# A change to a kernel

A Trainium2 kernel in Tile. Each change is traced through the code before it is run; then its result is given, and at the end why.

## The inputs

From the reference program:

~~~python
D_MODEL = 1024
BATCH = 1
SEQ = 256
DEPTH = 2
D_MIX = 2 * D_MODEL
ATTN_HEAD_DIM = 128
N_ATTN_HEADS = D_MODEL // ATTN_HEAD_DIM
D_ATTN = N_ATTN_HEADS * ATTN_HEAD_DIM
MOBA_BLOCK = 256
MOBA_TOPK = 3
Q_BLOCK = 128
SSD_HEAD_DIM = 64
D_SSD = D_MIX - D_ATTN
N_SSD_HEADS = D_SSD // SSD_HEAD_DIM
SSD_GROUPS = 2
SSD_STATE = 128
SSD_CONV = 4
SSD_CHUNK = 256
D_CONV_CH = D_SSD + 2 * SSD_GROUPS * SSD_STATE
D_IN_PROJ = 4 * D_ATTN + D_SSD + D_CONV_CH + N_SSD_HEADS
SEQ_ALIGN = 256
EPS = 1e-6
kernel_name = "hymba_moba_ssd_hybrid"
_drawn_inputs = setup_inputs
def setup_inputs(seed: int = 0) -> dict:
    key = jax.random.key(seed)
    ks = jax.random.split(key, 13)
    f32 = jnp.float32
    x = jax.random.normal(ks[0], (BATCH, SEQ, D_MODEL), f32)
    ln_w = 1.0 + 0.01 * jax.random.normal(ks[1], (DEPTH, D_MODEL), f32)
    w_in = jax.random.normal(ks[2], (DEPTH, D_MODEL, D_IN_PROJ), f32) * D_MODEL ** -0.5
    q_norm_w = 1.0 + 0.01 * jax.random.normal(ks[3], (DEPTH, ATTN_HEAD_DIM), f32)
    k_norm_w = 1.0 + 0.01 * jax.random.normal(ks[4], (DEPTH, ATTN_HEAD_DIM), f32)
    conv_w = jax.random.normal(ks[5], (DEPTH, SSD_CONV, D_CONV_CH), f32) * SSD_CONV ** -0.5
    conv_b = 0.01 * jax.random.normal(ks[6], (DEPTH, D_CONV_CH), f32)
    dt0 = jnp.exp(jax.random.uniform(ks[7], (DEPTH, N_SSD_HEADS), f32,
                                     minval=float(np.log(1e-3)), maxval=float(np.log(1e-1))))
    dt_bias = dt0 + jnp.log(-jnp.expm1(-dt0))
    a_log = jnp.log(jax.random.uniform(ks[8], (DEPTH, N_SSD_HEADS), f32, minval=1.0, maxval=16.0))
    d_skip = 1.0 + 0.01 * jax.random.normal(ks[9], (DEPTH, N_SSD_HEADS), f32)
    ssd_norm_w = 1.0 + 0.01 * jax.random.normal(ks[10], (DEPTH, D_SSD), f32)
    w_out = jax.random.normal(ks[11], (DEPTH, D_MIX, D_MODEL), f32) * D_MIX ** -0.5
    return {"x": x, "ln_w": ln_w, "w_in": w_in, "q_norm_w": q_norm_w, "k_norm_w": k_norm_w,
            "conv_w": conv_w, "conv_b": conv_b, "dt_bias": dt_bias, "a_log": a_log,
            "d_skip": d_skip, "ssd_norm_w": ssd_norm_w, "w_out": w_out}
def setup_inputs(seed=0):
    import zlib
    import numpy as np
    out = dict(_drawn_inputs(seed))
    spreads = {}
    factors = {'ln_w': 4.343,
     'q_norm_w': 8.0,
     'k_norm_w': 8.0,
     'conv_b': 4.821,
     'd_skip': 8.0,
     'ssd_norm_w': 6.874}
    for name, (base, spread) in spreads.items():
        noise = np.random.default_rng([zlib.crc32(name.encode()), seed]).standard_normal(out[name].shape)
        drawn = base * np.exp(spread * noise) if base else spread * noise
        out[name] = __import__('jax').numpy.asarray(drawn.astype(out[name].dtype))
    for name, factor in factors.items():
        out[name] = (out[name] * factor).astype(out[name].dtype)
    return out
~~~

## The kernel

This version passes the check below.

~~~python
from contextlib import ExitStack
import numpy as np
import concourse.bass as bass
import concourse.tile as tile
from concourse import mybir
from concourse._compat import with_exitstack
F32 = mybir.dt.float32
F32R = mybir.dt.float32r
AF = mybir.ActivationFunctionType
ALU = mybir.AluOpType
AX = mybir.AxisListType
P = 128
S = 256
D = 1024
KT = D // P
NL = 2
NH = 8
NS = 16
NG = 2
EPS = 1e-6
NEG = -1.0e36
C_QN, C_KN, C_CW, C_CB, C_SW, C_DS, C_LN, C_DTB, C_AL = 0, 1, 2, 50, 62, 70, 78, 86, 102
NPAR = 118
V_W = (348, 348, 344)
CHUNKS = [(n, 0, 8, 512) for n in ("q0", "k0")]
CHUNKS += [("v%d" % i, 0, 8, V_W[i]) for i in range(3)]
CHUNKS += [(n, 0, 8, 512) for n in ("q1", "k1", "x2", "x0", "x1", "g0", "g1", "z0", "z1")]
CHUNKS += [("oa%d" % i, 0, 8, 512) for i in range(2)]
CHUNKS += [("ob%d" % i, 8, 2, 512) for i in range(2)]
CHUNKS += [("oc%d" % i, 10, 6, 512) for i in range(2)]
KR = 2
KS = 2
NB = 8
def w_size():
    return NL * sum(P * k * w for _, _, k, w in CHUNKS)
class Weights:
    def __init__(self, nc, raw_pool, wh_pool, wl_pool, w):
        self.nc, self.w = nc, w
        self.raw_pool, self.wh_pool, self.wl_pool = raw_pool, wh_pool, wl_pool
        self.loads, self.subs, self.index = [], [], {}
        off = 0
        for l in range(NL):
            for name, _, kt, wd in CHUNKS:
                self.index[(l, name)] = len(self.subs)
                for r in range(kt // KR):
                    for s in range(KR // KS):
                        self.subs.append((len(self.loads), s, wd))
                    self.loads.append((off, wd))
                    off += P * KR * wd
        self.nload = 0
        self.raw = {}
        self.parts = {}
        self.done = [False] * len(self.subs)
        self.freed = 0
        self.prepped = 0
    def load(self, upto):
        while self.nload <= min(upto, len(self.loads) - 1):
            off, wd = self.loads[self.nload]
            n = KR * wd
            t = self.raw_pool.tile([P, KR, 512], F32, tag="raw", name=f"raw{self.nload}")
            src = self.w[off:off + P * n].rearrange("(p k n) -> p k n", p=P, k=KR)
            self.nc.sync.dma_start(t[:, :, :wd], src)
            self.raw[self.nload] = t
            self.nload += 1
    def pump(self, upto=None):
        nc = self.nc
        upto = len(self.subs) if upto is None else upto
        while self.prepped < upto and self.prepped - self.freed < NB:
            i = self.prepped
            li, s, wd = self.subs[i]
            self.load(li + (RAWB - 1 if s == 0 else RAWB - 1))
            src = self.raw[li][:, s * KS:(s + 1) * KS, :wd]
            h = self.wh_pool.tile([P, KS, 512], F32R, tag="wh", name=f"wh{i}")
            lo = self.wl_pool.tile([P, KS, 512], F32R, tag="wl", name=f"wl{i}")
            nc.scalar.copy(h[:, :, :wd], src)
            sub = nc.gpsimd if i in ON_POOL else nc.vector
            sub.tensor_tensor(lo[:, :, :wd], src, h[:, :, :wd].bitcast(F32), ALU.subtract)
            self.parts[i] = (h, lo)
            if s == KR // KS - 1:
                del self.raw[li]
            self.prepped += 1
    def free(self, i):
        self.done[i] = True
        while self.freed < len(self.subs) and self.done[self.freed]:
            self.parts.pop(self.freed, None)
            self.freed += 1
RAWB = 4
WARM = 10
ON_POOL = (0, 4)
URGENT = 400
@with_exitstack
def hybrid_kernel(ctx: ExitStack, tc: tile.TileContext, x, par, w, out):
    nc = tc.nc
    act, dve, pool, pe = nc.scalar, nc.vector, nc.gpsimd, nc.tensor
    const = ctx.enter_context(tc.tile_pool(name="const", bufs=1))
    keep = ctx.enter_context(tc.tile_pool(name="keep", bufs=1))
    tmp = ctx.enter_context(tc.tile_pool(name="tmp", bufs=2))
    small = ctx.enter_context(tc.tile_pool(name="small", bufs=4))
    raw_pool = ctx.enter_context(tc.tile_pool(name="raw_pool", bufs=RAWB))
    wh_pool = ctx.enter_context(tc.tile_pool(name="wh_pool", bufs=NB))
    wl_pool = ctx.enter_context(tc.tile_pool(name="wl_pool", bufs=NB))
    dram = ctx.enter_context(tc.tile_pool(name="dram", bufs=2, space=bass.MemoryType.DRAM))
    ps_p = ctx.enter_context(tc.tile_pool(name="ps_p", bufs=4, space=bass.MemoryType.PSUM))
    ps_s = ctx.enter_context(tc.tile_pool(name="ps_s", bufs=4, space=bass.MemoryType.PSUM))
    def bank(name):
        return ps_s.tile([P, 512], F32, tag="ps_s", name=name)
    ws = Weights(nc, raw_pool, wh_pool, wl_pool, w)
    x_sb = [keep.tile([P, D], F32, tag=f"x{t}", name=f"x{t}") for t in range(2)]
    nc.sync.dma_start(x_sb[0][:, :512], x[0:P, :512])
    nc.sync.dma_start(x_sb[0][:, 512:], x[0:P, 512:])
    par_sb = const.tile([P, NL * NPAR], F32, name="par_sb")
    ws.load(0)
    nc.sync.dma_start(par_sb, par)
    ws.load(1)
    nc.sync.dma_start(x_sb[1], x[P:2 * P, :])
    ones = const.tile([P, P], F32, name="ones")
    dve.memset(ones, 1.0)
    warm = ps_s.tile([P, 512], F32, tag="ps_s", name="warm")
    for i in range(WARM):
        pe.matmul(warm[:, 0:P], ones, ones, start=(i == 0), stop=(i == WARM - 1))
    io = tmp.tile([P, 512], F32, tag="th", name="io")
    pool.iota(io, pattern=[[1, 512]], base=-256, channel_multiplier=-1,
              allow_small_or_imprecise_dtypes=True)
    ident = const.tile([P, P], F32, name="ident")
    dve.tensor_scalar(ident, io[:, 256:384], 0.0, None, ALU.is_equal)
    tri = const.tile([P, 384], F32, name="tri")
    dve.tensor_scalar(tri, io[:, 128:512], 0.0, None, ALU.is_ge)
    base = const.tile([P, 384], F32, name="base")
    dve.tensor_scalar(base[:, 0:128], io[:, 256:384], 0.0, NEG, ALU.is_gt, ALU.mult)
    dve.tensor_scalar(base[:, 128:384], io[:, 128:384], 0.0, NEG, ALU.is_gt, ALU.mult)
    dve.tensor_tensor(base[:, 0:128], base[:, 0:128], io[:, 256:384], ALU.add)
    dve.tensor_tensor(base[:, 128:384], base[:, 128:384], io[:, 128:384], ALU.add)
    mhalf = const.tile([P, 8], F32, name="mhalf")
    dve.memset(mhalf, -0.5)
    def rpow(o, i):
        n = i.shape[-1]
        pool.tensor_tensor(o, i, mhalf[:, :n], ALU.pow)
    def split(h, l, src):
        act.copy(h, src)
        dve.tensor_tensor(l, src, h.bitcast(F32), ALU.subtract)
    tasks = []
    now = [0]
    def resume(g):
        d = next(g, None)
        if d is not None:
            tasks.append((now[0] + d, g))
    def tick():
        now[0] += 1
        due = [z for z in tasks if z[0] <= now[0]]
        tasks[:] = [z for z in tasks if z[0] > now[0]]
        for _, g in due:
            resume(g)
    def drain():
        while tasks:
            tick()
    def mm_tokens(L, name, t, lh, ll, ps, start, stop, last, cols=None):
        i0 = ws.index[(L, name)]
        k0, kt, wd = next((k, n, c) for nm, k, n, c in CHUNKS if nm == name)
        ts = slice(t * P, (t + 1) * P)
        cs = slice(*(cols or (0, wd)))
        for s in range(kt // KS):
            ws.pump()
            wh, wl = ws.parts[i0 + s]
            for kk in range(KS):
                kl = k0 % KT + s * KS + kk
                first = start and s == 0 and kk == 0
                final = stop and s * KS + kk == kt - 1
                pe.matmul(ps[:, cs], lh[:, kl, ts], wh[:, kk, cs], start=first, stop=False)
                pe.matmul(ps[:, cs], ll[:, kl, ts], wh[:, kk, cs], start=False, stop=False)
                pe.matmul(ps[:, cs], lh[:, kl, ts], wl[:, kk, cs], start=False, stop=final)
            if last:
                ws.free(i0 + s)
            tick()
    def mm_pair(L, name, pr, lh, ll, ps, last):
        i0 = ws.index[(L, name)]
        for s in range(KT // KS):
            ws.pump()
            wh, wl = ws.parts[i0 + s]
            for kk in range(KS):
                k = s * KS + kk
                for c in range(2):
                    o = ps[:, c * S:(c + 1) * S]
                    cs = slice((pr * 2 + c) * P, (pr * 2 + c + 1) * P)
                    pe.matmul(o, wh[:, kk, cs], lh[:, k, :], start=(k == 0 and c == 0), stop=False)
                    pe.matmul(o, wh[:, kk, cs], ll[:, k, :], start=False, stop=False)
                    pe.matmul(o, wl[:, kk, cs], lh[:, k, :], start=False,
                              stop=(k == KT - 1 and c == 1))
            if last:
                ws.free(i0 + s)
            tick()
    def urgent():
        return tc.high_priority(offset=URGENT)
    def pre_norm(L, t, hT, lT, ms, wait, first=False):
        xs = x_sb[t]
        with urgent():
            me = small.tile([P, 1], F32, tag="me", name="me")
            dve.scalar_tensor_tensor(me, ms[:, 0:1], EPS, ms[:, 1:2], ALU.add, ALU.add)
            rs = small.tile([P, 1], F32, tag="rs", name="rs")
            rpow(rs, me)
            hn = tmp.tile([P, D], F32, tag="sq", name="hn", bufs=1)
            for half in range(2):
                cs = slice(half * 512, (half + 1) * 512)
                if half == 0:
                    dve.tensor_scalar(hn[:, cs], xs[:, cs], rs, None, ALU.mult)
                else:
                    act.activation(hn[:, cs], xs[:, cs], AF.Copy, scale=rs)
        yield wait
        hw = []
        with urgent():
            for half in range(2):
                tp = bank("tp")
                for j in range(4):
                    k = half * 4 + j
                    pe.transpose(tp[:, j * P:(j + 1) * P], hn[:, k * P:(k + 1) * P], ident)
                c0 = L * NPAR + C_LN + half * 4
                hw.append(tmp.tile([P, 4, P], F32, tag="xd", name="hw"))
                dve.tensor_tensor(hw[half], tp.rearrange("p (j n) -> p j n", j=4),
                                  par_sb[:, c0:c0 + 4].unsqueeze(2).to_broadcast([P, 4, P]),
                                  ALU.mult)
        if first:
            yield 0
        with urgent():
            for half in range(2):
                o = (slice(None), slice(half * 4, half * 4 + 4), slice(t * P, (t + 1) * P))
                act.copy(hT[o], hw[half])
            for half in range(2):
                o = (slice(None), slice(half * 4, half * 4 + 4), slice(t * P, (t + 1) * P))
                dve.tensor_tensor(lT[o], hw[half], hT[o].bitcast(F32), ALU.subtract)
    def square_sum(t, j, ms):
        with urgent():
            junk = tmp.tile([P, 512], F32, tag="th", name="junk")
            act.activation(junk, x_sb[t][:, j * 512:(j + 1) * 512], AF.Square, scale=1.0 / 32.0,
                           accum_out=ms[:, j:j + 1])
    def qk_post(L, ps, c, t, dst, col, a, b):
        sq = tmp.tile([P, 512], F32, tag="th", name="qsq")
        ss = small.tile([P, 4], F32, tag="ss", name="ss")
        for j in range(4):
            js = slice(j * P, (j + 1) * P)
            act.activation(sq[:, js], ps[:, js], AF.Square, accum_out=ss[:, j:j + 1])
        se = small.tile([P, 4], F32, tag="se", name="se")
        dve.tensor_scalar(se, ss, a, b, ALU.mult, ALU.add)
        rr = small.tile([P, 4], F32, tag="rr", name="rr")
        rpow(rr, se)
        qn = tmp.tile([P, 512], F32, tag="cv", name="qn")
        dve.tensor_tensor(qn.rearrange("p (h d) -> p h d", h=4),
                          ps.rearrange("p (h d) -> p h d", h=4),
                          rr.unsqueeze(2).to_broadcast([P, 4, P]), ALU.mult)
        yield 4
        tp = bank("qtp")
        for j in range(4):
            pe.transpose(tp[:, j * P:(j + 1) * P], qn[:, j * P:(j + 1) * P], ident)
        act.activation(dst[:, 4 * c:4 * c + 4, t * P:(t + 1) * P],
                       tp.rearrange("p (h n) -> p h n", h=4), AF.Copy,
                       scale=par_sb[:, L * NPAR + col:L * NPAR + col + 1])
    def attn_head(h, qT, kT, v_sb, aT, wait):
        yield wait
        sp = bank("sp")
        pe.matmul(sp[:, 0:128], qT[:, h, 0:128], kT[:, h, 0:128], start=True, stop=True)
        pe.matmul(sp[:, 128:384], qT[:, h, 128:256], kT[:, h, :], start=True, stop=True)
        sc = tmp.tile([P, 384], F32, tag="sc", name="sc")
        dve.scalar_tensor_tensor(sc, base, 2.0 ** -(h + 1), sp[:, 0:384], ALU.mult, ALU.add)
        mx = small.tile([P, 2], F32, tag="mx", name="mx")
        dve.tensor_reduce(mx[:, 0:1], sc[:, 0:128], AX.X, ALU.max, negate=True)
        dve.tensor_reduce(mx[:, 1:2], sc[:, 128:384], AX.X, ALU.max, negate=True)
        sm = small.tile([P, 2], F32, tag="sm", name="sm")
        act.activation(sc[:, 0:128], sc[:, 0:128], AF.Exp, bias=mx[:, 0:1], accum_out=sm[:, 0:1])
        act.activation(sc[:, 128:384], sc[:, 128:384], AF.Exp, bias=mx[:, 1:2],
                       accum_out=sm[:, 1:2])
        ri = small.tile([P, 2], F32, tag="ri", name="ri")
        dve.reciprocal(ri, sm)
        dve.tensor_scalar(sc[:, 0:128], sc[:, 0:128], ri[:, 0:1], None, ALU.mult)
        dve.tensor_scalar(sc[:, 128:384], sc[:, 128:384], ri[:, 1:2], None, ALU.mult)
        yield 5
        pp = bank("pp")
        for j in range(3):
            pe.transpose(pp[:, j * P:(j + 1) * P], sc[:, j * P:(j + 1) * P], ident)
        pT = tmp.tile([P, 384], F32, tag="pT", name="pT")
        act.copy(pT, pp[:, 0:384])
        yield 2
        po = bank("po")
        hs = slice(h * P, (h + 1) * P)
        pe.matmul(po[:, 0:256], v_sb[:, 0, hs], pT[:, 0:256], start=True, stop=False)
        pe.matmul(po[:, 128:256], v_sb[:, 1, hs], pT[:, 256:384], start=False, stop=True)
        act.copy(aT[:, h, :], po[:, 0:256])
    def decay(L, dtr, dt, dth, ac, nac, cb):
        pc = L * NPAR
        def sm_tile(name):
            return small.tile([P, 2, NS], F32, tag=name, name=name, bufs=1)
        ab, e1, zd, z2, pl, da = (sm_tile(n) for n in ("ab", "e1", "zd", "z2", "pl", "da"))
        act.activation(ab, dtr, AF.Abs)
        act.activation(e1, ab, AF.Exp, scale=-1.0)
        dve.tensor_scalar(zd, e1, 2.0, None, ALU.add)
        dve.reciprocal(zd, zd)
        dve.tensor_tensor(zd, zd, e1, ALU.mult)
        dve.tensor_tensor(z2, zd, zd, ALU.mult)
        dve.tensor_scalar(pl, z2, 1.0 / 17.0, None, ALU.mult)
        for i in range(7, 0, -1):
            dve.scalar_tensor_tensor(pl, pl, 1.0 / (2 * i + 1), z2, ALU.add, ALU.mult)
        dve.scalar_tensor_tensor(pl, pl, 1.0, zd, ALU.add, ALU.mult)
        dve.tensor_scalar(pl, pl, 2.0, None, ALU.mult)
        dve.scalar_tensor_tensor(dt, dtr, 0.0, pl, ALU.max, ALU.add)
        ea = small.tile([P, NS], F32, tag="ea", name="ea", bufs=1)
        act.activation(ea, par_sb[:, pc + C_AL:pc + C_AL + NS], AF.Exp)
        dve.tensor_tensor(da, dt, ea.unsqueeze(1).to_broadcast([P, 2, NS]), ALU.mult)
        dve.tensor_scalar(dth, dt, 0.5, None, ALU.mult)
        yield 6
        cp = bank("cp")
        pe.matmul(cp[:NS, 0:256], da[:, 0, :], tri[:, 128:384], start=True, stop=False)
        pe.matmul(cp[:NS, 128:256], da[:, 1, :], tri[:, 128:256], start=False, stop=True)
        cT = small.tile([NS, S], F32, tag="cT", name="cT", bufs=1)
        dve.tensor_copy(cT, cp[:NS, 0:256])
        cd = dram.tile([NS * S], F32, tag="cd", name=f"cd{L}")
        nc.sync.dma_start(cd.rearrange("(h s) -> h s", h=NS), cT)
        for g in range(NG):
            src = cd[g * 8 * S:(g + 1) * 8 * S].unsqueeze(0).broadcast_to([P, 8 * S])
            nc.sync.dma_start(cb[g].rearrange("p h s -> p (h s)"), src)
        yield 1
        cq = bank("cq")
        for t in range(2):
            pe.transpose(cq[:, t * NS:(t + 1) * NS], cT[:, t * P:(t + 1) * P], ident[:NS, :NS])
        dve.tensor_copy(ac, cq[:, 0:NS])
        dve.tensor_scalar(nac, cq[:, NS:2 * NS], -1.0, None, ALU.mult)
    def conv(L, ps, pr, dst):
        pc = L * NPAR
        rw = tmp.tile([P, 2, S + 3], F32, tag="rw", name="rw")
        dve.memset(rw[:, :, 0:3], 0.0)
        act.copy(rw[:, :, 3:S + 3], ps.rearrange("p (c n) -> p c n", c=2))
        cv = tmp.tile([P, 2, S], F32, tag="cv", name="cv")
        for c in range(2):
            ct = 2 * pr + c
            def cw(k):
                o = pc + C_CW + k * 12 + ct
                return par_sb[:, o:o + 1]
            act.activation(cv[:, c, :], ps[:, c * S:(c + 1) * S], AF.Identity,
                           bias=par_sb[:, pc + C_CB + ct:pc + C_CB + ct + 1], scale=cw(3))
            for k in range(3):
                dve.scalar_tensor_tensor(cv[:, c, :], rw[:, c, k:k + S], cw(k), cv[:, c, :],
                                         ALU.mult, ALU.add)
        th = tmp.tile([P, 2, S], F32, tag="th", name="th")
        act.activation(th, cv, AF.Tanh, scale=0.5)
        dve.scalar_tensor_tensor(dst, th, 1.0, cv, ALU.add, ALU.mult)
    def cb_mask(bc, g, cm):
        yield 4
        bp = bank("bp")
        pe.matmul(bp[:, 0:256], bc[:, g, 0:128], bc[:, 2 + g, :], start=True, stop=True)
        pe.matmul(bp[:, 256:384], bc[:, g, 128:256], bc[:, 2 + g, 128:256], start=True, stop=True)
        dve.scalar_tensor_tensor(cm[:, 0:256], bp[:, 0:256], 0.25, tri[:, 128:384],
                                 ALU.mult, ALU.mult)
        dve.scalar_tensor_tensor(cm[:, 256:384], bp[:, 256:384], 0.25, tri[:, 128:256],
                                 ALU.mult, ALU.mult)
    def ssd_quarter(L, pr, x2, dth, ac, nac, cb, cm, dsh):
        g, q = pr // 2, pr % 2
        e_lo = cb[g][:, 4 * q:4 * q + 4, :]
        e_hi = keep.tile([P, 4, P], F32, tag="ehi", name=f"ehi{pr}_{L}", bufs=2)
        for j in range(4):
            h = 4 * pr + j
            act.activation(e_hi[:, j, :], e_lo[:, j, 128:256], AF.Relu, bias=nac[:, h:h + 1])
            dve.tensor_scalar(e_lo[:, j, :], e_lo[:, j, :], ac[:, h:h + 1], 0.0,
                              ALU.subtract, ALU.max)
        act.activation(e_hi, e_hi, AF.Exp, scale=-1.0)
        act.activation(e_lo, e_lo, AF.Exp, scale=-1.0)
        dve.tensor_tensor(e_hi, e_hi, cm[:, 256:384].unsqueeze(1).to_broadcast([P, 4, P]), ALU.mult)
        dve.tensor_tensor(e_lo, e_lo, cm[:, 0:256].unsqueeze(1).to_broadcast([P, 4, S]), ALU.mult)
        yield 4
        tp = bank("xtp")
        xd = tmp.tile([P, 2, 256], F32, tag="xd", name="xd")
        for t in range(2):
            for j in range(2):
                pe.transpose(tp[:, (2 * t + j) * P:(2 * t + j + 1) * P],
                             x2[:, 2 * pr + j, t * P:(t + 1) * P], ident)
        for t in range(2):
            dve.tensor_tensor(
                xd[:, t, :].rearrange("p (h d) -> p h d", h=4),
                tp[:, t * 256:(t + 1) * 256].rearrange("p (h d) -> p h d", h=4),
                dth[:, t, pr * 4:(pr + 1) * 4].unsqueeze(2).to_broadcast([P, 4, 64]), ALU.mult)
        yield 4
        yp = bank("yp")
        for i in range(2):
            for r in range(2):
                j = 2 * i + r
                h = 4 * pr + j
                xs = slice(j * 64, (j + 1) * 64)
                o = slice(r * 64, (r + 1) * 64)
                pe.matmul(yp[o, i * S:(i + 1) * S], xd[:, 0, xs], e_lo[:, j, :],
                          start=True, stop=False)
                pe.matmul(yp[o, i * S + 128:(i + 1) * S], xd[:, 1, xs], e_hi[:, j, :],
                          start=False, stop=True)
        for i in range(2):
            ct = 2 * pr + i
            dve.scalar_tensor_tensor(x2[:, ct, :], x2[:, ct, :], dsh[:, ct:ct + 1],
                                     yp[:, i * S:(i + 1) * S], ALU.mult, ALU.add)
    def silu2(ps):
        th = tmp.tile([P, 512], F32, tag="th", name="thz")
        act.activation(th, ps, AF.Tanh, scale=0.5)
        g2 = tmp.tile([P, 512], F32, tag="cv", name="g2z")
        dve.scalar_tensor_tensor(g2, th, 1.0, ps, ALU.add, ALU.mult)
        return g2.rearrange("p (c n) -> p c n", c=2)
    def group_norm(L, g, y, sh, sl):
        pc = L * NPAR
        gs = slice(4 * g, 4 * g + 4)
        sq = tmp.tile([P, 4, S], F32, tag="sq", name="ysq", bufs=1)
        act.activation(sq, y[:, gs, :], AF.Square)
        sr = tmp.tile([P, S], F32, tag="sr", name="sr", bufs=1)
        dve.tensor_reduce(sr, sq.rearrange("p c n -> p n c"), AX.X, ALU.add)
        yield 3
        np_ = bank("np")
        for t in range(2):
            pe.matmul(np_[:, t:t + 1], sr[:, t * P:(t + 1) * P], ones[:, 0:1],
                      start=True, stop=True)
        nv = small.tile([P, 2], F32, tag="nv", name="nv")
        dve.tensor_scalar(nv, np_[:, 0:2], 1.0 / 512.0, 4.0 * EPS, ALU.mult, ALU.add)
        rn = small.tile([P, 2], F32, tag="rn", name="rn")
        rpow(rn, nv)
        dg = tmp.tile([P, S], F32, tag="sr", name="dg", bufs=1)
        for t in range(2):
            ts = slice(t * P, (t + 1) * P)
            dve.tensor_scalar(dg[:, ts], ident, rn[:, t:t + 1], None, ALU.mult)
        yield 2
        rg = bank("rg")
        for t in range(2):
            ts = slice(t * P, (t + 1) * P)
            pe.matmul(rg[:, ts], ones, dg[:, ts], start=True, stop=True)
        for c in range(4):
            ct = 4 * g + c
            dve.scalar_tensor_tensor(y[:, ct, :], y[:, ct, :],
                                     par_sb[:, pc + C_SW + ct:pc + C_SW + ct + 1], rg[:, 0:256],
                                     ALU.mult, ALU.mult)
            if c % 2:
                split(sh[:, ct - 1:ct + 1, :], sl[:, ct - 1:ct + 1, :], y[:, ct - 1:ct + 1, :])
    hT = lT = None
    msum = [None, None]
    for t in range(2):
        msum[t] = small.tile([P, 2], F32, tag="ms", name=f"ms{t}")
    for j in range(2):
        square_sum(0, j, msum[0])
    for L in range(NL):
        pc = L * NPAR
        if L == 0:
            hT = keep.tile([P, KT, S], F32R, tag="hT", name=f"hT{L}")
            lT = keep.tile([P, KT, S], F32R, tag="lT", name=f"lT{L}")
            with tc.manual_schedule(engines={mybir.EngineType.Activation, mybir.EngineType.DVE,
                                             mybir.EngineType.PE}):
                start = pre_norm(L, 0, hT, lT, msum[0], 0, True)
                next(start)
                next(start)
                ws.pump(1)
                next(start, None)
                ws.pump(2)
            ws.pump(4)
            for j in range(2):
                square_sum(1, j, msum[1])
        resume(pre_norm(L, 1, hT, lT, msum[1], 7))
        qT = keep.tile([P, NH, S], F32, tag="qT", name=f"qT{L}")
        kT = keep.tile([P, NH, S], F32, tag="kT", name=f"kT{L}")
        v_sb = keep.tile([P, 2, D], F32, tag="v", name=f"v{L}")
        aT = keep.tile([P, NH, S], F32, tag="aT", name=f"aT{L}")
        cb = [keep.tile([P, 8, S], F32, tag=f"cb{g}", name=f"cb{g}_{L}") for g in range(NG)]
        def sm_tile(name):
            return small.tile([P, 2, NS], F32, tag=name, name=name, bufs=1)
        dtr, dt, dth = (sm_tile(n) for n in ("dtr", "dt", "dth"))
        ac, nac = (small.tile([P, NS], F32, tag=n, name=n, bufs=1) for n in ("ac", "nac"))
        def qk(nm, c, t):
            ps = ps_p.tile([P, 512], F32, tag="ps_p", name=f"{nm}{c}{t}")
            mm_tokens(L, f"{nm}{c}", t, hT, lT, ps, True, True, t == 1)
            if nm == "q":
                resume(qk_post(L, ps, c, t, qT, C_QN, 1.0, P * EPS))
            else:
                resume(qk_post(L, ps, c, t, kT, C_KN, 1.0 / P, EPS))
        for t in range(2):
            qk("q", 0, t)
            qk("k", 0, t)
        for c in range(3):
            for t in range(2):
                ps = ps_p.tile([P, 512], F32, tag="ps_p", name=f"v{c}{t}")
                mm_tokens(L, f"v{c}", t, hT, lT, ps, True, True, t == 1)
                c0 = 348 * c
                n = min(348, D - c0)
                act.copy(v_sb[:, t, c0:c0 + n], ps[:, :n])
                if c == 2:
                    dve.tensor_tensor(dtr[:, t, :], ps[:, n:n + NS],
                                      par_sb[:, pc + C_DTB:pc + C_DTB + NS], ALU.add)
        resume(decay(L, dtr, dt, dth, ac, nac, cb))
        for h in range(4):
            resume(attn_head(h, qT, kT, v_sb, aT, 1 + 4 * h))
        for nm in ("q", "k"):
            for t in range(2):
                qk(nm, 1, t)
        for h in range(4, 8):
            resume(attn_head(h, qT, kT, v_sb, aT, 6 + 4 * (h - 4)))
        x2 = keep.tile([P, 8, S], F32, tag="x2", name=f"x2_{L}")
        bc = keep.tile([P, 4, S], F32, tag="bc", name=f"bc{L}")
        cms = []
        for pr in (4, 5, 0, 1, 2, 3):
            ps = ps_p.tile([P, 512], F32, tag="ps_p", name=f"xb{pr}")
            mm_pair(L, f"x{pr // 2}", pr % 2, hT, lT, ps, pr % 2 == 1)
            if pr >= 4:
                conv(L, ps, pr, bc[:, 2 * pr - 8:2 * pr - 6, :])
                if pr == 5:
                    for g in range(NG):
                        cms.append(tmp.tile([P, 384], F32, tag="cm", name=f"cm{g}"))
                        resume(cb_mask(bc, g, cms[g]))
                    dsh = small.tile([P, 8], F32, tag="dsh", name="dsh", bufs=1)
                    dve.tensor_scalar(dsh, par_sb[:, pc + C_DS:pc + C_DS + 8], 0.5, None, ALU.mult)
            else:
                conv(L, ps, pr, x2[:, 2 * pr:2 * pr + 2, :])
                resume(ssd_quarter(L, pr, x2, dth, ac, nac, cb, cms[pr // 2], dsh))
        ah = keep.tile([P, 8, S], F32R, tag="qT", name=f"ah{L}")
        al = keep.tile([P, 8, S], F32R, tag="kT", name=f"al{L}")
        for pr in range(4):
            ps = ps_p.tile([P, 512], F32, tag="ps_p", name=f"g{pr}")
            mm_pair(L, f"g{pr // 2}", pr % 2, hT, lT, ps, pr % 2 == 1)
            hs = slice(2 * pr, 2 * pr + 2)
            dve.scalar_tensor_tensor(aT[:, hs, :], silu2(ps), 0.5, aT[:, hs, :],
                                     ALU.mult, ALU.mult)
            split(ah[:, hs, :], al[:, hs, :], aT[:, hs, :])
        sh = keep.tile([P, 8, S], F32R, tag="cb0", name=f"sh{L}")
        sl = keep.tile([P, 8, S], F32R, tag="cb1", name=f"sl{L}")
        for pr in range(4):
            ps = ps_p.tile([P, 512], F32, tag="ps_p", name=f"z{pr}")
            mm_pair(L, f"z{pr // 2}", pr % 2, hT, lT, ps, pr % 2 == 1)
            ys = x2[:, 2 * pr:2 * pr + 2, :]
            dve.tensor_tensor(ys, ys, silu2(ps), ALU.mult)
            if pr % 2 == 1:
                resume(group_norm(L, pr // 2, x2, sh, sl))
        po = {}
        for j in range(2):
            for t in range(2):
                po[t, j] = ps_p.tile([P, 512], F32, tag="ps_p", name=f"o{t}{j}")
                mm_tokens(L, f"oa{j}", t, ah, al, po[t, j], True, False, t == 1)
        drain()
        for j in range(2):
            for t in range(2):
                mm_tokens(L, f"ob{j}", t, sh, sl, po[t, j], False, False, t == 1)
        region = tc.manual_schedule(engines={mybir.EngineType.PE})
        for t in range(2):
            msum[t] = small.tile([P, 2], F32, tag="ms", name=f"ms{t}")
            if t == 1:
                region.__enter__()
            for j in range(2):
                mm_tokens(L, f"oc{j}", t, sh, sl, po[t, j], False, True, t == 1)
                for a, b in [(0, 256), (256, 512)] if L == NL - 1 and t == j == 1 else [(0, 512)]:
                    cs = slice(j * 512 + a, j * 512 + b)
                    xs = x_sb[t][:, cs]
                    with urgent():
                        dve.tensor_tensor(xs, xs, po[t, j][:, a:b], ALU.add)
                    if L == NL - 1:
                        nc.sync.dma_start(out[t * P:(t + 1) * P, cs], xs)
                if L < NL - 1:
                    square_sum(t, j, msum[t])
            if t == 0 and L < NL - 1:
                hT = keep.tile([P, KT, S], F32R, tag="hT", name=f"hT{L + 1}")
                lT = keep.tile([P, KT, S], F32R, tag="lT", name=f"lT{L + 1}")
                resume(pre_norm(L + 1, 0, hT, lT, msum[0], 2))
        drain()
        region.__exit__(None, None, None)
def layout(inputs):
    f = {n: np.asarray(a) for n, a in inputs.items()}
    cuts = {"q": 0, "k": 1024, "v": 2048, "g": 3072, "z": 4096, "x": 5120}
    ws, ps = [], []
    for l in range(NL):
        wi, wo = f["w_in"][l], f["w_out"][l]
        vd = np.concatenate([wi[:, 2048:3072], wi[:, 6656:6672]], axis=1)
        for name, k0, kt, wd in CHUNKS:
            i = int(name[-1])
            if name[0] == "o":
                src = wo[k0 * P:(k0 + kt) * P, i * 512:(i + 1) * 512]
            elif name[0] == "v":
                src = vd[:, i * 348:i * 348 + wd]
            else:
                c0 = cuts[name[0]] + i * 512
                src = wi[:, c0:c0 + wd]
            ws.append(src.reshape(kt // KR, KR, P, wd).transpose(0, 2, 1, 3).reshape(-1))
        cols = [f["q_norm_w"][l][:, None], f["k_norm_w"][l][:, None]]
        cols += [f["conv_w"][l][k].reshape(12, P).T for k in range(4)]
        cols += [f["conv_b"][l].reshape(12, P).T, f["ssd_norm_w"][l].reshape(8, P).T,
                 np.repeat(f["d_skip"][l], 64).reshape(8, P).T, f["ln_w"][l].reshape(8, P).T,
                 np.broadcast_to(f["dt_bias"][l], (P, NS)), np.broadcast_to(f["a_log"][l], (P, NS))]
        ps.append(np.concatenate(cols, axis=1))
    return {"x": f["x"].reshape(S, D), "par": np.concatenate(ps, axis=1),
            "w": np.concatenate(ws)}
_INS = ["x", "par", "w"]
_OUTS = [((S, D), "float32")]
def kernel(**inputs):
    import numpy as _np
    import concourse.bacc as _bacc
    import concourse.tile as _tile
    from concourse import mybir as _mybir
    from concourse.bass_utils import run_bass_kernel_spmd as _run
    nc = _bacc.Bacc("TRN2", target_bir_lowering=False, num_devices=1)
    arrays, args = {}, []
    laid = layout(inputs)
    for name in _INS:
        a = _np.ascontiguousarray(laid[name])
        arrays[f"in_{name}_dram"] = a
        args.append(nc.dram_tensor(f"in_{name}_dram", a.shape, _mybir.dt.from_np(a.dtype), kind="ExternalInput").ap())
    for i, (shape, dtype) in enumerate(_OUTS):
        dt = _mybir.dt.from_np(_np.dtype(dtype))
        args.append(nc.dram_tensor(f"out_{i}_dram", shape, dt, kind="ExternalOutput").ap())
    with _tile.TileContext(nc, schedule_with_timeline_sim=True) as tc:
        hybrid_kernel(tc, *args)
    r = _run(nc, [arrays], core_ids=[0])
    got = tuple(r.results[0][f"out_{i}_dram"] for i in range(len(_OUTS)))
    return got[0].reshape(1, S, D)
~~~

## The check

Each version is built for the chip and then run in the instruction-level simulator with its race detector on. The run must end, and the outputs must be finite and agree with the reference within bounds. A version can fail by a data race, a semaphore race, a deadlock, NaN or inf, wrong values, a read of memory that it has not written, or a refusal by the build. The simulator fills memory that was never written with NaN and refuses most reads of bytes that still belong to an earlier tile. Tile gives a tile its slot at its first write; tiles of one tag take their slots in the order in which the code first writes them, while other ready work may be reordered; a deadlock over slots is found when the kernel is built.

## Change 1, to the kernel above

~~~diff
--- before.py
+++ after.py
@@ -22,15 +22,15 @@
 C_QN, C_KN, C_CW, C_CB, C_SW, C_DS, C_LN, C_DTB, C_AL = 0, 1, 2, 50, 62, 70, 78, 86, 102
 NPAR = 118
 V_W = (348, 348, 344)
-CHUNKS = [(n, 0, 8, 512) for n in ("q0", "k0")]
-CHUNKS += [("v%d" % i, 0, 8, V_W[i]) for i in range(3)]
-CHUNKS += [(n, 0, 8, 512) for n in ("q1", "k1", "x2", "x0", "x1", "g0", "g1", "z0", "z1")]
+CHUNKS = [("v%d" % i, 0, 8, V_W[i]) for i in range(3)]
+CHUNKS += [(n, 0, 8, 512) for n in ("q0", "k0", "q1", "k1", "x2", "x0", "x1", "g0", "g1", "z0", "z1")]
 CHUNKS += [("oa%d" % i, 0, 8, 512) for i in range(2)]
 CHUNKS += [("ob%d" % i, 8, 2, 512) for i in range(2)]
 CHUNKS += [("oc%d" % i, 10, 6, 512) for i in range(2)]
 KR = 2
 KS = 2
 NB = 8
+NX = P * KT * S
 def w_size():
     return NL * sum(P * k * w for _, _, k, w in CHUNKS)
 class Weights:
@@ -38,7 +38,7 @@
         self.nc, self.w = nc, w
         self.raw_pool, self.wh_pool, self.wl_pool = raw_pool, wh_pool, wl_pool
         self.loads, self.subs, self.index = [], [], {}
-        off = 0
+        off = NX
         for l in range(NL):
             for name, _, kt, wd in CHUNKS:
                 self.index[(l, name)] = len(self.subs)
@@ -106,13 +106,16 @@
         return ps_s.tile([P, 512], F32, tag="ps_s", name=name)
     ws = Weights(nc, raw_pool, wh_pool, wl_pool, w)
     x_sb = [keep.tile([P, D], F32, tag=f"x{t}", name=f"x{t}") for t in range(2)]
-    nc.sync.dma_start(x_sb[0][:, :512], x[0:P, :512])
-    nc.sync.dma_start(x_sb[0][:, 512:], x[0:P, 512:])
     par_sb = const.tile([P, NL * NPAR], F32, name="par_sb")
-    ws.load(0)
-    nc.sync.dma_start(par_sb, par)
-    ws.load(1)
-    nc.sync.dma_start(x_sb[1], x[P:2 * P, :])
+    nc.scalar.dma_start(par_sb, par)
+    xT = keep.tile([P, KT, S], F32, tag="aT", name="xT")
+    xsrc = w[0:NX].rearrange("(p k n) -> p k n", p=P, k=KT)
+    for s in range(KT // KS):
+        ks = slice(s * KS, (s + 1) * KS)
+        nc.sync.dma_start(xT[:, ks, :], xsrc[:, ks, :])
+        ws.load(s)
+    for t in range(2):
+        nc.sync.dma_start(x_sb[t], x[t * P:(t + 1) * P, :])
     ones = const.tile([P, P], F32, name="ones")
     dve.memset(ones, 1.0)
     warm = ps_s.tile([P, 512], F32, tag="ps_s", name="warm")
@@ -153,21 +156,21 @@
     def drain():
         while tasks:
             tick()
-    def mm_tokens(L, name, t, lh, ll, ps, start, stop, last, cols=None):
+    def mm_tokens(L, name, ts, lh, ll, pss, start, stop, last):
         i0 = ws.index[(L, name)]
         k0, kt, wd = next((k, n, c) for nm, k, n, c in CHUNKS if nm == name)
-        ts = slice(t * P, (t + 1) * P)
-        cs = slice(*(cols or (0, wd)))
         for s in range(kt // KS):
             ws.pump()
             wh, wl = ws.parts[i0 + s]
-            for kk in range(KS):
-                kl = k0 % KT + s * KS + kk
-                first = start and s == 0 and kk == 0
-                final = stop and s * KS + kk == kt - 1
-                pe.matmul(ps[:, cs], lh[:, kl, ts], wh[:, kk, cs], start=first, stop=False)
-                pe.matmul(ps[:, cs], ll[:, kl, ts], wh[:, kk, cs], start=False, stop=False)
-                pe.matmul(ps[:, cs], lh[:, kl, ts], wl[:, kk, cs], start=False, stop=final)
+            for t, ps in zip(ts, pss):
+                tl = slice(t * P, (t + 1) * P)
+                for kk in range(KS):
+                    kl = k0 % KT + s * KS + kk
+                    first = start and s == 0 and kk == 0
+                    final = stop and s * KS + kk == kt - 1
+                    pe.matmul(ps[:, :wd], lh[:, kl, tl], wh[:, kk, :wd], start=first, stop=False)
+                    pe.matmul(ps[:, :wd], ll[:, kl, tl], wh[:, kk, :wd], start=False, stop=False)
+                    pe.matmul(ps[:, :wd], lh[:, kl, tl], wl[:, kk, :wd], start=False, stop=final)
             if last:
                 ws.free(i0 + s)
             tick()
@@ -190,7 +193,7 @@
             tick()
     def urgent():
         return tc.high_priority(offset=URGENT)
-    def pre_norm(L, t, hT, lT, ms, wait, first=False):
+    def pre_norm(L, t, hT, lT, ms, wait):
         xs = x_sb[t]
         with urgent():
             me = small.tile([P, 1], F32, tag="me", name="me")
@@ -217,8 +220,6 @@
                 dve.tensor_tensor(hw[half], tp.rearrange("p (j n) -> p j n", j=4),
                                   par_sb[:, c0:c0 + 4].unsqueeze(2).to_broadcast([P, 4, P]),
                                   ALU.mult)
-        if first:
-            yield 0
         with urgent():
             for half in range(2):
                 o = (slice(None), slice(half * 4, half * 4 + 4), slice(t * P, (t + 1) * P))
@@ -226,6 +227,37 @@
             for half in range(2):
                 o = (slice(None), slice(half * 4, half * 4 + 4), slice(t * P, (t + 1) * P))
                 dve.tensor_tensor(lT[o], hw[half], hT[o].bitcast(F32), ALU.subtract)
+    def first_tokens(s, hr, lr):
+        ks = slice(s * KS, (s + 1) * KS)
+        for k in range(s * KS, (s + 1) * KS):
+            act.activation(hr[:, k, :], xT[:, k, :], AF.Copy, scale=par_sb[:, C_LN + k:C_LN + k + 1])
+        dve.tensor_tensor(xT[:, ks, :], xT[:, ks, :],
+                          par_sb[:, C_LN + s * KS:C_LN + (s + 1) * KS].unsqueeze(2)
+                          .to_broadcast([P, KS, S]), ALU.mult)
+        dve.tensor_tensor(lr[:, ks, :], xT[:, ks, :], hr[:, ks, :].bitcast(F32), ALU.subtract)
+    def first_scale(rs):
+        for t in range(2):
+            ms = small.tile([P, 2], F32, tag="ms", name=f"ms{t}")
+            for j in range(2):
+                square_sum(t, j, ms)
+            me = small.tile([P, 1], F32, tag="me", name="me")
+            dve.scalar_tensor_tensor(me, ms[:, 0:1], EPS, ms[:, 1:2], ALU.add, ALU.add)
+            rpow(rs[:, t:t + 1], me)
+    def first_norm(rs, hT, lT):
+        dg = tmp.tile([P, S], F32, tag="sr", name="dg0", bufs=1)
+        for t in range(2):
+            tl = slice(t * P, (t + 1) * P)
+            dve.tensor_scalar(dg[:, tl], ident, rs[:, t:t + 1], None, ALU.mult)
+        yield 2
+        rg = bank("rg0")
+        for t in range(2):
+            tl = slice(t * P, (t + 1) * P)
+            pe.matmul(rg[:, tl], ones, dg[:, tl], start=True, stop=True)
+        for half in range(2):
+            ks = slice(half * 4, half * 4 + 4)
+            dve.tensor_tensor(xT[:, ks, :], xT[:, ks, :],
+                              rg[:, 0:S].unsqueeze(1).to_broadcast([P, 4, S]), ALU.mult)
+            split(hT[:, ks, :], lT[:, ks, :], xT[:, ks, :])
     def square_sum(t, j, ms):
         with urgent():
             junk = tmp.tile([P, 512], F32, tag="th", name="junk")
@@ -429,62 +461,64 @@
                 split(sh[:, ct - 1:ct + 1, :], sl[:, ct - 1:ct + 1, :], y[:, ct - 1:ct + 1, :])
     hT = lT = None
     msum = [None, None]
-    for t in range(2):
-        msum[t] = small.tile([P, 2], F32, tag="ms", name=f"ms{t}")
-    for j in range(2):
-        square_sum(0, j, msum[0])
     for L in range(NL):
         pc = L * NPAR
         if L == 0:
             hT = keep.tile([P, KT, S], F32R, tag="hT", name=f"hT{L}")
             lT = keep.tile([P, KT, S], F32R, tag="lT", name=f"lT{L}")
-            with tc.manual_schedule(engines={mybir.EngineType.Activation, mybir.EngineType.DVE,
-                                             mybir.EngineType.PE}):
-                start = pre_norm(L, 0, hT, lT, msum[0], 0, True)
-                next(start)
-                next(start)
-                ws.pump(1)
-                next(start, None)
-                ws.pump(2)
-            ws.pump(4)
-            for j in range(2):
-                square_sum(1, j, msum[1])
-        resume(pre_norm(L, 1, hT, lT, msum[1], 7))
-        qT = keep.tile([P, NH, S], F32, tag="qT", name=f"qT{L}")
-        kT = keep.tile([P, NH, S], F32, tag="kT", name=f"kT{L}")
+            hv = keep.tile([P, KT, S], F32R, tag="qT", name="hr")
+            lv = keep.tile([P, KT, S], F32R, tag="kT", name="lr")
+            with tc.manual_schedule(engines={mybir.EngineType.Activation, mybir.EngineType.DVE}):
+                for s in range(KT // KS):
+                    first_tokens(s, hv, lv)
+                    ws.pump(s + 1)
+            rs0 = small.tile([P, 2], F32, tag="rs0", name="rs0", bufs=1)
+            first_scale(rs0)
+        else:
+            hv, lv = hT, lT
+            resume(pre_norm(L, 1, hT, lT, msum[1], 7))
         v_sb = keep.tile([P, 2, D], F32, tag="v", name=f"v{L}")
-        aT = keep.tile([P, NH, S], F32, tag="aT", name=f"aT{L}")
         cb = [keep.tile([P, 8, S], F32, tag=f"cb{g}", name=f"cb{g}_{L}") for g in range(NG)]
         def sm_tile(name):
             return small.tile([P, 2, NS], F32, tag=name, name=name, bufs=1)
         dtr, dt, dth = (sm_tile(n) for n in ("dtr", "dt", "dth"))
         ac, nac = (small.tile([P, NS], F32, tag=n, name=n, bufs=1) for n in ("ac", "nac"))
-        def qk(nm, c, t):
-            ps = ps_p.tile([P, 512], F32, tag="ps_p", name=f"{nm}{c}{t}")
-            mm_tokens(L, f"{nm}{c}", t, hT, lT, ps, True, True, t == 1)
-            if nm == "q":
-                resume(qk_post(L, ps, c, t, qT, C_QN, 1.0, P * EPS))
-            else:
-                resume(qk_post(L, ps, c, t, kT, C_KN, 1.0 / P, EPS))
-        for t in range(2):
-            qk("q", 0, t)
-            qk("k", 0, t)
+        def qk(nm, c):
+            pss = [ps_p.tile([P, 512], F32, tag="ps_p", name=f"{nm}{c}{t}") for t in range(2)]
+            mm_tokens(L, f"{nm}{c}", (0, 1), hT, lT, pss, True, True, True)
+            for t in range(2):
+                if nm == "q":
+                    resume(qk_post(L, pss[t], c, t, qT, C_QN, 1.0, P * EPS))
+                else:
+                    resume(qk_post(L, pss[t], c, t, kT, C_KN, 1.0 / P, EPS))
         for c in range(3):
-            for t in range(2):
-                ps = ps_p.tile([P, 512], F32, tag="ps_p", name=f"v{c}{t}")
-                mm_tokens(L, f"v{c}", t, hT, lT, ps, True, True, t == 1)
-                c0 = 348 * c
-                n = min(348, D - c0)
-                act.copy(v_sb[:, t, c0:c0 + n], ps[:, :n])
-                if c == 2:
-                    dve.tensor_tensor(dtr[:, t, :], ps[:, n:n + NS],
-                                      par_sb[:, pc + C_DTB:pc + C_DTB + NS], ALU.add)
+            pss = [ps_p.tile([P, 512], F32, tag="ps_p", name=f"v{c}{t}") for t in range(2)]
+            mm_tokens(L, f"v{c}", (0, 1), hv, lv, pss, True, True, True)
+            if L == 0 and c == 0:
+                resume(first_norm(rs0, hT, lT))
+            c0 = 348 * c
+            n = min(348, D - c0)
+            for t, ps in enumerate(pss):
+                b = par_sb[:, pc + C_DTB:pc + C_DTB + NS]
+                if L == 0:
+                    act.activation(v_sb[:, t, c0:c0 + n], ps[:, :n], AF.Copy, scale=rs0[:, t:t + 1])
+                else:
+                    act.copy(v_sb[:, t, c0:c0 + n], ps[:, :n])
+                if c == 2 and L == 0:
+                    dve.scalar_tensor_tensor(dtr[:, t, :], ps[:, n:n + NS], rs0[:, t:t + 1], b,
+                                             ALU.mult, ALU.add)
+                elif c == 2:
+                    dve.tensor_tensor(dtr[:, t, :], ps[:, n:n + NS], b, ALU.add)
         resume(decay(L, dtr, dt, dth, ac, nac, cb))
+        qT = keep.tile([P, NH, S], F32, tag="qT", name=f"qT{L}")
+        kT = keep.tile([P, NH, S], F32, tag="kT", name=f"kT{L}")
+        qk("q", 0)
+        qk("k", 0)
+        aT = keep.tile([P, NH, S], F32, tag="aT", name=f"aT{L}")
         for h in range(4):
-            resume(attn_head(h, qT, kT, v_sb, aT, 1 + 4 * h))
-        for nm in ("q", "k"):
-            for t in range(2):
-                qk(nm, 1, t)
+            resume(attn_head(h, qT, kT, v_sb, aT, 5 + 4 * h))
+        qk("q", 1)
+        qk("k", 1)
         for h in range(4, 8):
             resume(attn_head(h, qT, kT, v_sb, aT, 6 + 4 * (h - 4)))
         x2 = keep.tile([P, 8, S], F32, tag="x2", name=f"x2_{L}")
@@ -526,18 +560,18 @@
         for j in range(2):
             for t in range(2):
                 po[t, j] = ps_p.tile([P, 512], F32, tag="ps_p", name=f"o{t}{j}")
-                mm_tokens(L, f"oa{j}", t, ah, al, po[t, j], True, False, t == 1)
+                mm_tokens(L, f"oa{j}", (t,), ah, al, (po[t, j],), True, False, t == 1)
         drain()
         for j in range(2):
             for t in range(2):
-                mm_tokens(L, f"ob{j}", t, sh, sl, po[t, j], False, False, t == 1)
+                mm_tokens(L, f"ob{j}", (t,), sh, sl, (po[t, j],), False, False, t == 1)
         region = tc.manual_schedule(engines={mybir.EngineType.PE})
         for t in range(2):
             msum[t] = small.tile([P, 2], F32, tag="ms", name=f"ms{t}")
             if t == 1:
                 region.__enter__()
             for j in range(2):
-                mm_tokens(L, f"oc{j}", t, sh, sl, po[t, j], False, True, t == 1)
+                mm_tokens(L, f"oc{j}", (t,), sh, sl, (po[t, j],), False, True, t == 1)
                 for a, b in [(0, 256), (256, 512)] if L == NL - 1 and t == j == 1 else [(0, 512)]:
                     cs = slice(j * 512 + a, j * 512 + b)
                     xs = x_sb[t][:, cs]
@@ -556,7 +590,7 @@
 def layout(inputs):
     f = {n: np.asarray(a) for n, a in inputs.items()}
     cuts = {"q": 0, "k": 1024, "v": 2048, "g": 3072, "z": 4096, "x": 5120}
-    ws, ps = [], []
+    ws, ps = [f["x"].reshape(S, KT, P).transpose(2, 1, 0).reshape(-1)], []
     for l in range(NL):
         wi, wo = f["w_in"][l], f["w_out"][l]
         vd = np.concatenate([wi[:, 2048:3072], wi[:, 6656:6672]], axis=1)
~~~

### Trace

**Step 1. The hunks in order.**
- CHUNKS puts v0..v2 before q0 and k0. `NX = P * KT * S` is the size of a prefix in `w`, and `off = NX`.
- The prologue loads `par` on the scalar queue, `xT` (keep, tag "aT") from `w[0:NX]`, raw loads 0..3, then both `x_sb` tiles.
- `mm_tokens` takes a tuple of token tiles and a list of PSUM tiles, and visits every token tile inside each `s`.
- `pre_norm` loses `first`. `first_tokens`, `first_scale` and `first_norm` are new.
- The layer loop: layer 0 gets `hv`, `lv` (tags "qT", "kT"). Layer 1 uses `hv, lv = hT, lT` and resumes `pre_norm(..., 7)`. v comes first, then q0, k0. Tiles qT, kT, aT are made later.
- The oa, ob, oc calls pass one-element tuples. `layout` prepends transposed x to `w`.

**Step 2. Does the prefix match its view?** `f["x"].reshape(S, KT, P).transpose(2, 1, 0)` has order (p, k, n), 128·8·256 elements, which is NX. `xsrc` is `"(p k n) -> p k n"` with k=8, so n=256. Weights start at NX, and both `layout` and `Weights` walk the same CHUNKS. It agrees.

**Step 3. Are weight slots freed in use order?** Uses are v0, v1, v2, q0, k0, q1, k1, x2, ..., the new CHUNKS order. Each of these has 4 subs, freed per `s` since `last` is True. `ws.pump()` holds at most NB=8. At v0 s=0, subs 0..7 are prepared and 0 is freed after both token tiles. At oa, `(t,)` with `t == 1` frees on the second pass: oa0 keeps 4 subs live while up to 8 fit. For raw, sub 0 asks for load 3 (already issued) and sub 1 asks for load 4, whose slot belonged to raw0; raw0's readers are the Activation copy and the Pool subtraction, both issued before it. No cycle shows.

**Step 4. Layer 0, the raw path.** In `first_tokens`, Activation writes `hr[:, k, :]` from `xT` scaled by the ln column. DVE then multiplies `xT` in place and subtracts into `lr`. The DVE write of `xT` follows Activation's read, an overlap Tile tracks. For s=0..3 all eight k planes of `hv`, `lv`, all 256 tokens, are written before v0. `C_LN + k` indexes layer 0's eight ln columns. Layer 0's v0 therefore reads written data for t=0 and t=1.

**Step 5. Layer 0, the scale.** `first_scale` fills `rs0[:, 0:1]` and `rs0[:, 1:2]` by Pool pow on SBUF. `mhalf[:, :1]` was set by memset, and Pool touches no PSUM, as the Trainium skill's GPSIMD page demands. v is scaled per token partition, and dtr gets `ps * rs0 + b`. Both are algebraically right, since rs is a per-token factor.

**Step 6. `first_norm` timing and aliases.** It is resumed after v0 (now=4) and yields 2, so its rest runs at now=6, inside v1. `rg0` takes two `start=True` matmuls on disjoint columns, each complete alone. By the Trainium skill's PSUM page the second start clears only bits, not the first result. `hT`, `lT` are then fully written before q0, at now=12. The last `xT` access is here too. `aT` of the same tag is first written in `attn_head`, later. `hr`, `lr` end with v2; `qT`, `kT` are first written in `qk_post`, four ticks after q0. These aliases close by order.

**Step 7. PSUM tiles.** `qk` and v hold two ps_p tiles at once, with 4 slots. Each token tile has its own bank and its own `first`, at s=0, kk=0. `qk_post` reads `ps` before its first yield, and `resume` runs it at once after the group. It holds.

**Step 8. Attention waits.** After k0, the k posts finish at +4, and head 0 starts at +5 during k1. Heads 4..7 start at 6 or more after k1, while k1's posts end at +4. qT and kT heads are written first.

**Step 9. Layer 1: who writes hT for token tile 1, and before which read?** At the end of layer 0, with t == 0, `hT` and `lT` of layer 1 are created and `resume(pre_norm(L + 1, 0, hT, lT, msum[0], 2))` writes only `slice(0, 128)` of the last dimension. The final `drain()` finishes that task.

Then at L=1 the code runs `hv, lv = hT, lT` and `resume(pre_norm(L, 1, hT, lT, msum[1], 7))`. That call executes up to `yield wait`: me, rs and hn only. The remainder, which writes `hT[..., 128:256]`, becomes due seven ticks later.

In the passing code, q0 t=0 and k0 t=0 consumed eight ticks before the first t=1 read, so seven sufficed. Now the first group is `mm_tokens(L, f"v{c}", (0, 1), hv, lv, pss, ...)`.

By hand:
- s=0, tick count 0: t=0 reads `lh[:, 0, 0:128]`, written. t=1 then reads `lh[:, 0, 128:256]`, with the pre_norm remainder not yet issued.
- v0 s=1, 2, 3 do the same; four ticks have passed after v0.
- v1 s=0 and s=1 also read the missing columns. Ticks 5 and 6 follow.
- v1 s=2 reads planes 4 and 5, then tick 7 fires and the writes are issued at last.

So seven sub-steps, v0's four and v1's first three, read t=1 columns ahead of their writer.

**Step 10. Could dependency tracking repair that?** A read traced before any write of those bytes has no producer to wait for. The later write becomes a write after read, ordered behind the matmuls. `urgent()` changes priority, not that dependence. Nothing in `drain()` helps, since the layer 1 task for t=1 is resumed after it.

**Step 11. What do the bytes hold?** `hT` has tag "hT" in `keep` with bufs=1, so the layer 1 tile occupies layer 0's slot. Columns 128:256 still hold layer 0's data and have not been written under the new name. The stated simulator refuses a read of bytes still belonging to an earlier tile, so this is met before any numeric comparison. `lT` is in the same state.

**Step 12. Remaining places.** The oa, ob and oc calls only change argument form. `msum` is None in layer 0 but is not read there; layer 1 reads values set by the oc loop. `par` on the scalar queue is an ordinary DMA with tracked dependencies. Growth in SBUF is `rs0`, a few bytes; xT, hr and lr reuse slots of their own size.

**Step 13. Weighing.** Layer 0 traces clean. In layer 1 the first t=1 matmul of v0 reads `hT[:, 0, 128:256]`, whose writer is issued seven ticks later. This follows from program order, so it holds on every schedule. The forecast is a refused read of bytes not written under that tile; wrong values would be only what remained if the read went through.

Verdict before the run: it reads memory that it has not written, or goes out of bounds (chance of passing: 3 in 100).

### Result

The version read memory that it had not written, or went out of bounds.

~~~text
RuntimeError: Attempt to read data for sbuf tensor hT1_2568 (id: 418) accessed memory that's potentially conflicting with
  - hT0_129 (line 467, id: 20)
~~~

## Trying a fix

Step 9 found this fault. `hT1_2568` is layer 1's `hT`, and `hT0_129` is layer 0's tile in its slot. The token-1 matmuls of `v0` read columns 128:256 before `pre_norm(..., 7)` writes them. The writer must be issued before `v0`.

~~~diff
--- before.py
+++ after.py
@@ -477,5 +477,6 @@
         else:
             hv, lv = hT, lT
-            resume(pre_norm(L, 1, hT, lT, msum[1], 7))
+            resume(pre_norm(L, 1, hT, lT, msum[1], 0))
+            drain()
         v_sb = keep.tile([P, 2, D], F32, tag="v", name=f"v{L}")
         cb = [keep.tile([P, 8, S], F32, tag=f"cb{g}", name=f"cb{g}_{L}") for g in range(NG)]
~~~

The task list is empty when layer 1 begins, so `drain()` runs one tick and issues the transposes and both writes of columns 128:256 before `v0`. Tokens 0:128 were written by the previous drain. No tile is added. The same tag order stays for `xd`, `sq` and the PSUM banks. What remains is a second fault that the refused read hid, such as wrong values in the rescaled layer 0; steps 4 to 8 make that unlikely. Chance of passing: 90 in 100.

The patched version passed the check.

The pass confirms that issuing both writes of columns 128:256 before `v0` closes the fault; the patched version was not run on a chip. It is a cure. It gives up placing that work among the matmuls. Another place is `v0` in two passes in layer 1, token 0 first, with a wait of at most 4. The forecast's "Tokens 0:128 were written by the previous drain" is false: they were issued at oc0's second tick with t=1.

## Why change 1 failed

Deciding rule, from the code and the message: a read issued before its writer has no producer to wait for, and in a slot that an earlier tile has written it finds the former tile's bytes. Before the change, `qk("q", 0, t)` and `qk("k", 0, t)` at t=0 gave 8 ticks, more than the wait of 7. By the code, a chip would put layer 0's activations into layer 1's v for token tile 1, without an error (not run).

The trace in hindsight. Step 9 decided it, and its counts recount correctly: four plus three sub-steps early, against 8 ticks in the passing kernel. Step 11 rightly named the leftover `hT` tile. Four sentences are false. Step 3 says that each chunk in its list is freed per `s` since `last` is True; the x, g and z chunks go through `mm_pair` with `pr % 2 == 1` and are freed only on the second pass. Step 6 says that `qT`, `kT` are first written four ticks after q0; that holds for `qT`, but `kT` is first written four ticks after k0, eight after q0, which leaves the alias closed. Step 9 says that the final `drain()` finishes `pre_norm(L + 1, 0, ...)`; its wait of 2 falls due at the second tick of oc0's t=1 pass. Step 12 says "`msum` is None in layer 0 but is not read there"; in layer 0's oc loop `msum[t]` is set, then filled by `square_sum`, and `msum[0]` is read by `pre_norm(L + 1, 0, hT, lT, msum[0], 2)`. The result bears out step 10: neither `urgent()` nor dependency tracking supplied the missing order. The pass of the patched version supports the closed steps on aliases and slots.

To carry over. When groups are reordered or two token tiles are merged into one pass, recount the ticks between each deferred `resume(..., wait)` writer and the first read of its columns, in every layer and not only the specially treated first one.
